# A change to a kernel

A Trainium2 kernel in raw Bass. Each change is traced through the code before it is run; then its result is given, and at the end why.

## The inputs

From the reference program:

~~~python
D_MODEL = 1024
BATCH = 1
SEQ = 512
DEPTH = 1
GLA_HEADS = 4
GLA_DK = 64
GLA_DV = 128
GLA_LOWRANK = 16
GLA_GATE_NORM = 16.0
GLA_CHUNK = 64
SWA_HEADS = 8
SWA_KV_HEADS = 2
SWA_HD = 64
WINDOW = 128
ROPE_THETA = 500000.0
ROPE_DIMS = SWA_HD // 4
N_GROUPS = 4
EXPERTS_PER_GROUP = 8
TOP_K_IN_GROUP = 2
D_EXPERT = 256
EPS = 1e-6
GLA_WIDTH = GLA_HEADS * GLA_DV
SWA_WIDTH = SWA_HEADS * SWA_HD
MIX_WIDTH = GLA_WIDTH + SWA_WIDTH
IN_SIZES = (GLA_HEADS * GLA_DK,
            GLA_HEADS * GLA_DK,
            GLA_WIDTH,
            GLA_WIDTH,
            GLA_LOWRANK,
            SWA_WIDTH,
            SWA_KV_HEADS * SWA_HD,
            SWA_KV_HEADS * SWA_HD)
IN_WIDTH = sum(IN_SIZES)
kernel_name = "hymba_gla_swa_sink_hier_moe_adaln"
_drawn_inputs = setup_inputs
def setup_inputs(seed: int = 0) -> dict:
    key = jax.random.key(seed)
    ks = jax.random.split(key, 24)
    D, L = D_MODEL, DEPTH
    nrm = lambda k, shape, s: jax.random.normal(k, shape, jnp.float32) * s
    return {
        "x": nrm(ks[0], (BATCH, SEQ, D), 1.0),
        "c": nrm(ks[1], (BATCH, D), 1.0),
        "positions": (jnp.arange(SEQ, dtype=jnp.int32)[None, :]
                      + jax.random.randint(ks[2], (BATCH, 1), 0, 1024, dtype=jnp.int32)),
        "ada_w": nrm(ks[3], (L, D, 6 * D), D ** -0.5),
        "ada_b": nrm(ks[4], (L, 6 * D), 0.02),
        "norm_mix_g": 1.0 + nrm(ks[5], (L, D), 0.02),
        "w_in": nrm(ks[6], (L, D, IN_WIDTH), D ** -0.5),
        "gla_w_a2": nrm(ks[7], (L, GLA_LOWRANK, GLA_HEADS * GLA_DK), GLA_LOWRANK ** -0.5),
        "gla_b_a2": nrm(ks[8], (L, GLA_HEADS * GLA_DK), 0.02),
        "gla_norm_g": 1.0 + nrm(ks[9], (L, GLA_HEADS, GLA_DV), 0.02),
        "swa_sinks": nrm(ks[10], (L, SWA_HEADS), 0.5),
        "w_out": nrm(ks[11], (L, MIX_WIDTH, D), MIX_WIDTH ** -0.5),
        "norm_ffn_g": 1.0 + nrm(ks[12], (L, D), 0.02),
        "w_grp": nrm(ks[13], (L, D, N_GROUPS), D ** -0.5),
        "b_grp": nrm(ks[14], (L, N_GROUPS), 0.01),
        "w_exp": nrm(ks[15], (L, D, N_GROUPS * EXPERTS_PER_GROUP), D ** -0.5),
        "b_exp": nrm(ks[16], (L, N_GROUPS * EXPERTS_PER_GROUP), 0.01),
        "w_gate": nrm(ks[17], (L, N_GROUPS, EXPERTS_PER_GROUP, D, D_EXPERT), D ** -0.5),
        "w_up": nrm(ks[18], (L, N_GROUPS, EXPERTS_PER_GROUP, D, D_EXPERT), D ** -0.5),
        "w_down": nrm(ks[19], (L, N_GROUPS, EXPERTS_PER_GROUP, D_EXPERT, D), D_EXPERT ** -0.5),
        "final_norm_g": 1.0 + nrm(ks[20], (D,), 0.02),
    }
def setup_inputs(seed=0):
    import zlib
    import numpy as np
    out = dict(_drawn_inputs(seed))
    spreads = {}
    factors = {'gla_b_a2': 5.789,
     'gla_norm_g': 7.24,
     'swa_sinks': 17.935,
     'b_grp': 20.055,
     'b_exp': 20.404,
     'final_norm_g': 9.08,
     'norm_ffn_g': 4.301}
    for name, (base, spread) in spreads.items():
        noise = np.random.default_rng([zlib.crc32(name.encode()), seed]).standard_normal(out[name].shape)
        drawn = base * np.exp(spread * noise) if base else spread * noise
        out[name] = __import__('jax').numpy.asarray(drawn.astype(out[name].dtype))
    for name, factor in factors.items():
        out[name] = (out[name] * factor).astype(out[name].dtype)
    return out
~~~

## The kernel

This version passes the check below. Parts that the changes do not touch are left out, as marked.

~~~python
from contextlib import ExitStack
import numpy as np
import concourse.bass as bass
from concourse import mybir
P = 128
SEQ, D = 512, 1024
NB = SEQ // P
KD = D // P
GH, DK, DV, RANK = 4, 64, 128, 16
CHUNK = 64
SH, SKV, HD = 8, 2, 64
ROPE = HD // 4
# ... lines 13 to 15 left out
NE = NG * EPG
F = 256
FC = F // P
# ... lines 19 to 24 left out
WIN = CSV + SKV * HD
CHUNKS = [(CA, CA + 512), (CA + 512, WIN), (CQ, CV), (CV, CG), (CG, CA)]
NCH = len(CHUNKS)
PARTS = [1, 0, 2, 4, 3, 5]
PC = 512
NPC = 2 * len(PARTS)
KH = KD // 2
TILE = 64
DEEP = SEQ // TILE - 1
ROWS = SEQ
# ... lines 35 to 42 stand in the diff
AX = mybir.AxisListType.X
def _projected(n, first, second, mods=()):
    last = n + 1 == NB
    return ([first, ("gla_decay", n), ("probs_turn", n), second, *mods, ("gla_operands", n)] +
            ([] if last else [("attn_turn", n + 1)]) + [("attn_value", n), ("gla_scores", n)] +
            ([("gate_scale", 0), ("mix_turn", 0)] if last else [("attn_score", n + 1)]) + [("gla_output", n)] +
# ... lines 49 to 70 left out
def layer_kernel(nc, x, c, positions, ada_w, ada_b, norm_mix_g, w_in, gla_w_a2, gla_b_a2, gla_norm_g,
                 swa_sinks, w_out, norm_ffn_g, w_grp, b_grp, w_exp, b_exp, w_gate, w_up, w_down,
                 final_norm_g, out):
    h_rows = nc.dram_tensor("h_rows", [2 * SEQ, D], F32, kind="Internal").ap()
    y_rows = nc.dram_tensor("y_rows", [2 * SEQ, D], F32, kind="Internal").ap()
    table = nc.dram_tensor("pair_table", [ROWS * NE, 1], I32, kind="Internal").ap()
    with ExitStack() as ctx:
        def sb(name, shape, dt=F32):
            return ctx.enter_context(nc.sbuf_tensor(name, shape, dt))
        def sem(name):
            return ctx.enter_context(nc.semaphore(name))
        CW = [hi - lo for lo, hi in CHUNKS]
        ring = sb("ring", [P, KD * WIN])
# ... lines 84 to 90 left out
        wide = sb("wide", [P, KD * D])
# ... lines 92 to 98 left out
        hreg = sb("hreg", [P, KD * SEQ])
# ... lines 100 to 117 left out
        gkT = shared(2, 2048, 256).rearrange("p (h t) -> p h t", h=2)
        aT = shared(2, 2304, 512).rearrange("p (h t) -> p h t", h=GH)
# ... lines 120 to 128 stand in the diff
        skT = sb("skT", [P, SKV, NB, P])
        lowT = sb("lowT", [32, SEQ])
        wa2 = sb("wa2", [RANK + 1, GH * DK])
        fin_g = amp_f
        gt_fh = gt_f[:, 0:D // 2]
# ... lines 134 to 154 left out
        ps = [ctx.enter_context(nc.psum_tensor(f"ps{i}", [P, 512], F32)) for i in range(8)]
# ... lines 156 to 197 left out
        squares2, mean2, rstd2, h_ready = (
            sem(n) for n in ('squares2', 'mean2', 'rstd2', 'h_ready'))
        h_st0, h_st1, h_st2, h_st3 = (
            sem(n) for n in ('h_st0', 'h_st1', 'h_st2', 'h_st3'))
        h_turned, h_col = (
            sem(n) for n in ('h_turned', 'h_col'))
        logits_ready, logits_read, pairs_marked, places_ready = (
            sem(n) for n in ('logits_ready', 'logits_read', 'pairs_marked', 'places_ready'))
        slot_ready, router_step, router_exps, table_set = (
# ... lines 207 to 218 stand in the diff
            sem(n) for n in ('scat0', 'scat1', 'scat2', 'scat3'))
        e_turned, e_tokens_dve, e_tokens_act, e_gate_up = (
            sem(n) for n in ('e_turned', 'e_tokens_dve', 'e_tokens_act', 'e_gate_up'))
        e_silu, e_act, e_act_turned, e_act_copied = (
# ... lines 223 to 231 stand in the diff
            sem(n) for n in ('y_in3', 'y1_added', 'y2_added', 'y_squared'))
        y_mean, y_rstd, ynorm, out_done = (
# ... lines 234 to 237 left out
        x_v = x.rearrange("a (b p) d -> (a b) p d", p=P)
        out_v = out.rearrange("a (b p) d -> (a b) p d", p=P)
# ... lines 240 to 252 stand in the diff
        scat = [scat0, scat1, scat2, scat3]
        hb = hreg[:, 0:2 * D].rearrange("p (a d) -> p a d", a=2)
        hcT = hreg[:, 2 * D:3 * D].rearrange("p (k t) -> p k t", k=KD)
        rt = hreg[:, 3 * D:4 * D]
        mixT = [ring[:, at_c[0] + i * D:at_c[0] + (i + 1) * D].rearrange("p (k t) -> p k t", k=KD) for i in range(2)]
        sq2t = ring[:, at_c[0] + 2 * D:at_c[0] + 3 * D]
# ... lines 259 to 268 left out
        pair_i = sb("pair_i", [P, 2 * NB], I32)
        halves = sb("halves", [P, 1])
        nths = rt[:, 924:924 + XT]
        depths = rt[:, 940:940 + DEEP]
        extra_i = rt[:, 948:949].bitcast(I32)
        xtile_i = rt[:, 950:950 + 2 * XT].bitcast(I32).rearrange("p (a n) -> p a n", a=2)
# ... lines 275 to 282 stand in the diff
        def take(n):
            EOFF[0] += n
# ... lines 285 to 291 stand in the diff
        xmask = take(XT * NE).rearrange("p (t n) -> p t n", t=XT)
        xdeep = take(DEEP * NE).rearrange("p (n m) -> p n m", n=NE)
        assert EOFF[0] <= NB * WIN
        padt = shared(1, 2048, ROWS * NE // P // 2).bitcast(I32)
        mo_t = shared(0, 3 * D, D)
        y_sb = [[ring[:, (2 * b + r) * D:(2 * b + r + 1) * D] for r in range(2)] for b in range(NB)]
# ... lines 298 to 311 left out
        def _(sp):
# ... lines 313 to 345 left out
            win(4)
            piece(11)
# ... lines 348 to 411 stand in the diff
                        .then_inc(y_in[r][b], 16)
            for b in range(NB):
# ... lines 414 to 419 left out
        def _(pool):
# ... lines 421 to 469 left out
            pool.dma_start(table.rearrange("(p a n) o -> p a (n o)", p=P, a=2),
                           padt.unsqueeze(1).broadcast_to([P, 2, ROWS * NE // P // 2])).then_inc(table_out, 16)
            for st in MIXER_ORDER:
# ... lines 473 to 476 left out
                elif st[0] == "places":
# ... lines 478 to 481 left out
                    for i in (b, NB + b):
                        pool.indirect_dma_start(
                            out=table, out_offset=bass.IndirectOffsetOnAxis(ap=slot_i[:, i:i + 1], axis=0),
                            in_=pair_i[:, i:i + 1], in_offset=None).then_inc(ids_out, 16)
                elif st == ("out_proj", 3, 0):
                    pool.wait_ge(mix_copied, 2 * NB)
                    for i in range(2):
                        pool.memset(hg[i], 0.0).then_inc(hg_init, 1)
                    pool.iota(depths, pattern=[[TILE, DEEP]], base=TILE, channel_multiplier=0, **imp)\
# ... lines 491 to 502 stand in the diff
            last_half = pool.to_reg(4 * SEQ - 1)
            def hold():
                pool.sem_inc(dma_let, 1)
            def gather(from_ids, into, done):
                pool.indirect_dma_start(out=into, out_offset=None, in_=h_rows,
                                        in_offset=bass.IndirectOffsetOnAxis(ap=from_ids, axis=0),
                                        bounds_check=last_row, oob_is_err=False).then_inc(done, 16)
            def scatter(at, src, done):
# ... lines 511 to 563 stand in the diff
        @block.scalar
        def _(act):
# ... lines 566 to 599 left out
            for st in MIXER_ORDER:
                kind = st[0]
                if kind in ("proj", "mod"):
# ... lines 603 to 610 left out
                    else:
                        i = st[1]
                        part, cols = PARTS[i // 2], slice((i % 2) * PC, (i % 2 + 1) * PC)
# ... lines 614 to 616 left out
                        if part == 5:
                            rows = slice((i % 2) * TILE, (i % 2 + 1) * TILE)
                            act.activation(gt_fh[rows, :], ps[bank_of(st)][rows, :], ACT.Copy).then_inc(turn_free, 1)
                        else:
                            act.activation(dst[:, cols], ps[bank_of(st)][:, :], ACT.Copy).then_inc(turn_free, 1)
                elif kind == "low_turn":
                    act.wait_ge(low_turned, 1)
                    act.activation(lowT[0:RANK, :], ps[7][0:RANK, :], ACT.Copy).then_inc(low_ready, 1)
# ... lines 625 to 635 left out
                elif kind == "attn_turn":
# ... lines 637 to 640 left out
                    for kv in range(SKV):
                        for half in range(2):
                            act.activation(skT[half * HD:(half + 1) * HD, kv, n, :], ps[4][kv * HD:(kv + 1) * HD, 0:P],
                                           ACT.Copy).then_inc(attn_copied, 1)
# ... lines 645 to 652 left out
                elif kind == "probs_turn":
                    n = st[1]
                    for i in range(1, 4, 2):
                        act.wait_ge(probs_turned, 4 * n + i + 1)
                        if n == 0:
                            act.activation(probsT[:, 2 * i:2 * i + 2, 1, :],
                                           ps[3 + i][:, :].rearrange("p (h c q) -> p h c q", h=2, c=2)[:, :, 1, :],
                                           ACT.Copy).then_inc(probs_copied, 1)
                        else:
                            act.activation(probsT[:, 2 * i:2 * i + 2, :, :],
                                           ps[3 + i][:, :].rearrange("p (h c q) -> p h c q", h=2, c=2),
                                           ACT.Copy).then_inc(probs_copied, 1)
# ... lines 665 to 687 left out
                elif kind == "gate":
                    b = st[1]
                    act.wait_ge(turn_free, TURN[("proj", 4, b)] + 1)
                    act.activation(proj[:, b, CG:CA], proj[:, b, CG:CA], ACT.Silu).then_inc(gate_ready, 1)
# ... lines 692 to 696 left out
                elif kind == "out_proj":
                    b, i = st[1:]
                    cols = slice(512 * i, 512 * (i + 1))
                    act.wait_ge(x1_done, 2 * b + i + 1)
                    act.activation(sq2t[:, cols], xres[:, b, cols], ACT.Square, scale=D ** -0.5,
# ... lines 702 to 707 stand in the diff
                                       ACT.Copy).then_inc(h_col, 1)
                elif kind == "gla_output":
# ... lines 710 to 713 left out
                    act.activation(osq, ps[2][:, :], ACT.Square).then_inc(gla_squared, 1)
            act.wait_ge(router_step, 1)
# ... lines 716 to 721 stand in the diff
                    .then_inc(e_tokens_act, 1)
            def silu(e, u):
                act.wait_ge(e_gate_up, e + 1)
                act.activation(sg[u % 2], ps[2 + u % 2][0:TILE, 0:F], ACT.Silu).then_inc(e_silu, 1)
            def hidden(e, u):
# ... lines 727 to 756 stand in the diff
                for i in range(2):
                    cols = slice(512 * i, 512 * (i + 1))
                    act.wait_ge(y2_added, 2 * b + i + 1)
                    act.activation(y_sb[b][0][:, cols], xres[:, b, cols], ACT.Square, scale=D ** -0.5,
                                   accum_out=ssq[:, 8 + 4 * i + b:9 + 4 * i + b]).then_inc(y_squared, 1)
        @block.vector
        def _(dve):
            links = [0]
            def link(ins):
                links[0] += 1
                ins.then_inc(chain, 1)
                dve.wait_ge(chain, links[0])
# ... lines 769 to 773 left out
            def piece(i):
# ... lines 775 to 780 left out
                for k in range(KD):
# ... lines 782 to 790 left out
                    else:
                        dve.wait_ge(ada_rows, KD * n + k - 1)
                        dve.scalar_tensor_tensor(out=to, in0=w, scalar=csil[:, k:k + 1], in1=to,
                                                 op0=ALU.mult, op1=ALU.add).then_inc(ada_rows, 1)
                dve.wait_ge(brow_in, 16 * (n + 1))
                dve.wait_ge(ada_rows, KD * n + KD - 1)
                dve.tensor_tensor(a[0:1, :], a[0:1, :], brow, ALU.add).then_inc(bias_added, 1)
                dve.wait_ge(ada_rows, KD * (n + 1))
                dve.wait_ge(bias_added, n + 1)
                dve.tensor_tensor(a, a, acc2, ALU.add).then_inc(acc_ready, 1)
            piece(0)
            dve.wait_ge(ssq_ready, NB)
            dve.tensor_scalar(ssq[:, 0:NB], ssq[:, 0:NB], 1.0 / D, EPS, ALU.mult, ALU.add).then_inc(mean1_ready, 1)
            for half in range(2):
# ... lines 805 to 814 left out
                dve.scalar_tensor_tensor(out=mcol[:, 3, cols], in0=mcol[:, 0, cols], scalar=1.0, in1=mcol[:, 2, cols],
                                         op0=ALU.add, op1=ALU.mult).then_inc(col_vec, 1)
                dve.wait_ge(col_vec, half + 1)
                for k in (4 * half, 4 * half + 2):
                    dve.wait_ge(x_turned, k + 1)
                    dve.tensor_scalar(hT[:, k, :], ps[X_BANK[k]][:, :], mcol[:, 3, k:k + 1], mcol[:, 1, k:k + 1],
                                      ALU.mult, ALU.add).then_inc(h_dve, 1)
# ... lines 822 to 836 left out
            dve.tensor_scalar(ang[:, 1, :], ang[:, 1, :], float(np.pi / 2), None, ALU.add).then_inc(ang_ready, 1)
# ... lines 838 to 850 left out
            for st in MIXER_ORDER:
# ... lines 852 to 946 left out
                elif kind == "gla_scores":
# ... lines 948 to 955 left out
                    for h in range(GH):
                        dve.scalar_tensor_tensor(out=state[CHUNK:P, h, :], in0=state[0:CHUNK, h, :],
                                                 scalar=dec[0:CHUNK, 2 * h:2 * h + 1], in1=kv[0:CHUNK, h, :],
                                                 op0=ALU.mult, op1=ALU.add).then_inc(gla_state, 1)
# ... lines 960 to 971 left out
                elif kind == "out_proj":
# ... lines 973 to 978 left out
                    dve.tensor_tensor(xres[:, b, cols], xres[:, b, cols], t, ALU.add).then_inc(x1_done, 1)
                elif kind == "norm2":
                    b = st[1]
                    dve.wait_ge(squares2, 2 * b + 2)
                    dve.scalar_tensor_tensor(out=ssq[:, 8 + b:9 + b], in0=ssq[:, 8 + b:9 + b], scalar=EPS,
# ... lines 984 to 990 stand in the diff
                        link(dve.scalar_tensor_tensor(out=hb[:, b % 2, cols], in0=xres[:, b, cols],
                                                      scalar=rstd[:, 8 + b:9 + b], in1=amp_f[:, cols],
                                                      op0=ALU.mult, op1=ALU.mult))
                        dve.tensor_tensor(hb[:, b % 2, cols], hb[:, b % 2, cols], sh_f[:, cols], ALU.add)\
                            .then_inc(h_ready, 1)
                elif kind == "router":
                    b = st[1]
                    dve.wait_ge(logits_ready, b + 1)
                    dve.tensor_tensor(lg[:, b, :], ps[0][:, 0:NR], br[:, :], ALU.add).then_inc(logits_read, 1)
# ... lines 1000 to 1011 left out
                    dve.tensor_tensor(cnt[:, b, :], oh1[:, b, :], oh2[:, b, :], ALU.add).then_inc(pairs_marked, 1)
                elif kind == "places":
# ... lines 1014 to 1019 left out
                    place = rt[:, 40:48].rearrange("p (r b) -> p b r", r=2)[:, b, :]
# ... lines 1021 to 1023 left out
                elif kind == "gla_output":
# ... lines 1025 to 1027 left out
                    for h in range(GH):
                        dve.scalar_tensor_tensor(out=state[0:CHUNK, h, :], in0=state[CHUNK:P, h, :],
                                                 scalar=dec[CHUNK:P, 2 * h + 1:2 * h + 2], in1=kv[CHUNK:P, h, :],
                                                 op0=ALU.mult, op1=ALU.add).then_inc(gla_state, 1)
# ... lines 1032 to 1045 left out
            dve.wait_ge(hg_init, 4)
            link(dve.tensor_tensor(xdeep, ps[2][:, 0:NE].unsqueeze(2).broadcast_to([P, NE, DEEP]),
                                   depths.unsqueeze(1).broadcast_to([P, NE, DEEP]), ALU.is_gt))
            dve.tensor_reduce(more, xdeep, AX, ALU.add).then_inc(router_step, 1)
            dve.wait_ge(router_step, 3)
            link(dve.tensor_tensor_scan(runs, ones[:, 0:NE], more, 0.0, ALU.mult, ALU.add))
            link(dve.tensor_copy(extra_i, runs[:, NE - 1:NE]))
# ... lines 1053 to 1058 stand in the diff
            link(dve.tensor_scalar(xcol[:, 3, :], xcol[:, 2, :], float(TILE * NE), float(TILE * NE),
                                   ALU.mult, ALU.add))
            link(dve.tensor_copy(xtile_i[:, 0, :], xcol[:, 0, :]))
            dve.tensor_copy(xtile_i[:, 1, :], xcol[:, 3, :]).then_inc(extra_ready, 1)
# ... lines 1063 to 1068 left out
            def turn(n, i):
                dve.wait_ge(e_turned, n + 1)
                dve.tensor_copy(heT[i][:, 0:4, :], ps[0][:, :].rearrange("p (k t) -> p k t", k=4))\
                    .then_inc(e_tokens_dve, 1)
# ... lines 1073 to 1111 stand in the diff
                for i in range(2):
                    cols = slice(512 * i, 512 * (i + 1))
                    dve.scalar_tensor_tensor(out=y1[:, cols], in0=y1[:, cols], scalar=topw[:, 0, b:b + 1],
                                             in1=xres[:, b, cols], op0=ALU.mult, op1=ALU.add).then_inc(y1_added, 1)
                for i in range(2):
# ... lines 1117 to 1120 left out
                    dve.scalar_tensor_tensor(out=xres[:, b, cols], in0=y2[:, cols], scalar=topw[:, 1, b:b + 1],
                                             in1=y1[:, cols], op0=ALU.mult, op1=ALU.add).then_inc(y2_added, 1)
            def finish(b):
                dve.wait_ge(y_squared, 2 * b + 2)
                dve.scalar_tensor_tensor(out=ssq[:, 8 + b:9 + b], in0=ssq[:, 8 + b:9 + b], scalar=EPS,
                                         in1=ssq[:, 12 + b:13 + b], op0=ALU.add, op1=ALU.add).then_inc(y_mean, 1)
# ... lines 1127 to 1139 left out
        def _(pe):
# ... lines 1141 to 1180 left out
            for st in MIXER_ORDER:
# ... lines 1182 to 1326 left out
                elif kind == "h_turn":
# ... lines 1328 to 1331 left out
                    for i in range(2):
                        pe.wait_ge(h_ready, 2 * b + i + 1)
# ... lines 1334 to 1336 left out
                        mm.then_inc(h_turned, 1)
# ... lines 1338 to 1352 left out
                elif kind == "places":
# ... lines 1354 to 1359 left out
                    here = ps[place_bank(b)][:, 0:NE]
                    for a in range(b):
                        pe.matmul(here, ones[:, :], cnt[:, a, :], start=a == 0, stop=False)
                    pe.matmul(here, ustrict[:, :], cnt[:, b, :], start=b == 0, stop=True).then_inc(places_ready, 1)
# ... lines 1364 to 1369 left out
            def turn_tile(src, done):
                for i in range(2):
                    for k in range(4 * i, 4 * i + 4):
                        rows = src.rearrange("t (p k) -> t k p", k=KD)[:, k, :]
                        mm = pe.transpose(ps[i][:, (k % 4) * P:(k % 4 + 1) * P], rows, ident[:, :])
                mm.then_inc(done, 1)
            def gate_up(bank, w, hx, done):
                for k in range(KD):
                    pe.matmul(ps[bank][0:TILE, 0:F], hx[:, k, :], wg_sb[w][:, k, :], start=k == 0, stop=k == KD - 1)
                    mm = pe.matmul(ps[bank][TILE:P, 0:F], hx[:, k, :], wu_sb[w][:, k, :], start=k == 0,
                                   stop=k == KD - 1)
                mm.then_inc(done, 1)
            def turn_hidden(bank, a, done):
                for f in range(FC):
                    mm = pe.transpose(ps[bank][:, f * TILE:(f + 1) * TILE], a[:, f * P:(f + 1) * P],
                                      ident[0:TILE, 0:TILE])
                mm.then_inc(done, 1)
            def down_tile(bank, w, a, done):
                for f in range(FC):
                    for i in range(2):
# ... lines 1390 to 1452 stand in the diff
def kernel(**inputs):
    import concourse.bacc as bacc
# ... lines 1455 to 1465 left out
~~~

## The check

Each version is built for the chip and then run in the instruction-level simulator with its race detector on. The run must end, and the outputs must be finite and agree with the reference within bounds. A version can fail by a data race, a semaphore race, a deadlock, NaN or inf, wrong values, a read of memory that it has not written, or a refusal by the build. The simulator fills memory that was never written with NaN and refuses most reads of bytes that still belong to an earlier tile.

## Change 1, to the kernel above

~~~diff
--- before.py
+++ after.py
@@ -35,8 +35,10 @@
 XT = 2 * SEQ // TILE - 1
 PAD = 8192
 BIG = 1.0e30
-SLOTS = 4
-NP = NE // 2
+SLOTS = 5
+OUTS = 4
+NT = NE + 1
+NP = (NT + 1) // 2
 F32, I32, U32 = mybir.dt.float32, mybir.dt.int32, mybir.dt.uint32
 ALU = mybir.AluOpType
 ACT = mybir.ActivationFunctionType
@@ -120,9 +122,9 @@
         state = shared(2, 2816, 512).rearrange("p (h v) -> p h v", h=GH)
         kdec = shared(2, 3328, 256)
         osq = shared(2, 3584, 512)
-        gt_a = sb("gt_a", [P, D])
+        early = sb("early", [P, 2 * D])
+        gt_a, sh_f = early[:, 0:D], early[:, D:2 * D]
         amp_f = sb("amp_f", [P, D])
-        sh_f = sb("sh_f", [P, D])
         gt_f = sb("gt_f", [P, D])
         gla_g = sb("gla_g", [P, GH * DV])
         sqT = sb("sqT", [P, 4, P])
@@ -207,12 +209,12 @@
             sem(n) for n in ('slot_ready', 'router_step', 'router_exps', 'table_set'))
         table_out, ids_out, tab_in, extra_ready = (
             sem(n) for n in ('table_out', 'ids_out', 'tab_in', 'extra_ready'))
-        w_in0, w_in1, w_in2, w_in3 = (
-            sem(n) for n in ('w_in0', 'w_in1', 'w_in2', 'w_in3'))
-        wd_in0, wd_in1, wd_in2, wd_in3 = (
-            sem(n) for n in ('wd_in0', 'wd_in1', 'wd_in2', 'wd_in3'))
-        hg_init, ids_ready, idx_ready, pair_ready = (
-            sem(n) for n in ('hg_init', 'ids_ready', 'idx_ready', 'pair_ready'))
+        w_in0, w_in1, w_in2, w_in3, w_in4 = (
+            sem(n) for n in ('w_in0', 'w_in1', 'w_in2', 'w_in3', 'w_in4'))
+        wd_in0, wd_in1, wd_in2, wd_in3, wd_in4 = (
+            sem(n) for n in ('wd_in0', 'wd_in1', 'wd_in2', 'wd_in3', 'wd_in4'))
+        hg_init, ids_ready, xids_in, xidx_ready = (
+            sem(n) for n in ('hg_init', 'ids_ready', 'xids_in', 'xidx_ready'))
         dma_let, gath0, gath1 = (
             sem(n) for n in ('dma_let', 'gath0', 'gath1'))
         scat0, scat1, scat2, scat3 = (
@@ -223,9 +225,8 @@
             sem(n) for n in ('e_silu', 'e_act', 'e_act_turned', 'e_act_copied'))
         e_down, e_out = (
             sem(n) for n in ('e_down', 'e_out'))
-        ov_ids, ov_idx, ov_free, ov_done = (
-            sem(n) for n in ('ov_ids', 'ov_idx', 'ov_free', 'ov_done'))
-        pe_let = sem('pe_let')
+        ov_free, ov_done, pe_let = (
+            sem(n) for n in ('ov_free', 'ov_done', 'pe_let'))
         fg_in, y_in0, y_in1, y_in2 = (
             sem(n) for n in ('fg_in', 'y_in0', 'y_in1', 'y_in2'))
         y_in3, y1_added, y2_added, y_squared = (
@@ -240,13 +241,15 @@
         gate_v = w_gate.rearrange("l g e (p k) f -> (l g e) p (k f)", k=KD)
         up_v = w_up.rearrange("l g e (p k) f -> (l g e) p (k f)", k=KD)
         down_v = w_down.rearrange("l g e (k p) d -> (l g e) p k d", p=P)
-        SLOT = 2 * KD * F + FC * D
-        slot = [ring[:, i * SLOT:(i + 1) * SLOT] for i in range(3)] + [wide[:, 0:SLOT]]
-        wg_sb = [t[:, 0:KD * F].rearrange("p (k f) -> p k f", k=KD) for t in slot]
-        wu_sb = [t[:, KD * F:2 * KD * F].rearrange("p (k f) -> p k f", k=KD) for t in slot]
-        wd_sb = [t[:, 2 * KD * F:SLOT].rearrange("p (k d) -> p k d", k=FC) for t in slot]
-        w_sem = [w_in0, w_in1, w_in2, w_in3]
-        wd_sem = [wd_in0, wd_in1, wd_in2, wd_in3]
+        PART = KD * F
+        part = [[ring[:, (3 * i + a) * PART:(3 * i + a + 1) * PART] for a in range(3)] for i in range(3)]
+        part += [[wide[:, a * PART:(a + 1) * PART] for a in range(3)]]
+        part += [[hreg[:, 0:PART], early[:, :], wide[:, 3 * PART:4 * PART]]]
+        wg_sb = [t[0].rearrange("p (k f) -> p k f", k=KD) for t in part]
+        wu_sb = [t[1].rearrange("p (k f) -> p k f", k=KD) for t in part]
+        wd_sb = [t[2].rearrange("p (k d) -> p k d", k=FC) for t in part]
+        w_sem = [w_in0, w_in1, w_in2, w_in3, w_in4]
+        wd_sem = [wd_in0, wd_in1, wd_in2, wd_in3, wd_in4]
         h_stored = [h_st0, h_st1, h_st2, h_st3]
         gath = [gath0, gath1]
         y_halves = y_rows.rearrange("r (a d) -> (r a) d", a=2)
@@ -275,8 +278,7 @@
         ids = rt[:, 640:640 + NE].bitcast(I32)
         scat_ids = rt[:, 672:672 + NE].bitcast(I32)
         gath_ids = rt[:, 704:704 + NP].bitcast(I32)
-        now = rt[:, 720:726].bitcast(I32)
-        xids = rt[:, 726:728].bitcast(I32)
+        xids = rt[:, 724:726].bitcast(I32)
         xrun = rt[:, 736:736 + 4 * NE].rearrange("p (a n) -> p a n", a=4)
         xcol = rt[:, 864:864 + 4 * XT].rearrange("p (a n) -> p a n", a=4)
         EOFF = [0]
@@ -285,7 +287,7 @@
             return pflat[:, EOFF[0] - n:EOFF[0]]
         hg = [take(D) for i in range(2)]
         heT = [take(KD * P).rearrange("p (k t) -> p k t", k=KD) for i in range(2)]
-        eo = [take(D // 2) for i in range(SLOTS)]
+        eo = [take(D // 2) for i in range(OUTS)]
         sg = [take(F)[TILE:P, :] for i in range(2)]
         eact = [take(F)[0:TILE, :] for i in range(2)]
         eactT = [take(FC * TILE).rearrange("p (c t) -> p c t", c=FC) for i in range(2)]
@@ -348,64 +350,59 @@
             sp.wait_ge(turn_ready, TURN[("mod", NPC - 1)] + 1)
             sp.dma_start(wout_sb, w_out_v).then_inc(wout_in, 16)
             def gates(e, u):
-                sp.dma_start(slot[u][:, 0:KD * F], gate_v[e]).then_inc(w_sem[u], 16)
-                sp.dma_start(slot[u][:, KD * F:2 * KD * F], up_v[e]).then_inc(w_sem[u], 16)
-            def expert(e, u):
-                gates(e, u)
+                sp.dma_start(part[u][0], gate_v[e]).then_inc(w_sem[u], 16)
+                sp.dma_start(part[u][1], up_v[e]).then_inc(w_sem[u], 16)
+            def downs(e, u):
                 sp.dma_start(wd_sb[u], down_v[e]).then_inc(wd_sem[u], 16)
-            def store_h(b):
-                sp.wait_ge(h_ready, 2 * (b + 1))
-                for r in range(2):
-                    sp.dma_start(h_rows[r * SEQ + b * P:r * SEQ + (b + 1) * P, :], hb[:, b % 2, :])\
-                        .then_inc(h_stored[b], 16)
+            def places_of(e, at, n):
+                with nc.allow_non_contiguous_dma("one id a place"):
+                    for a in range(2):
+                        sp.dma_start(xids[a * TILE:(a + 1) * TILE, 0:1],
+                                     table[bass.ds(at, TILE * NE), :]
+                                     .rearrange("(q e) o -> q (e o)", e=NE)[:, bass.ds(e, 1)]).then_inc(xids_in, 16)
             sp.wait_ge(turn_ready, len(TURN))
-            expert(0, 0)
-            store_h(0)
+            gates(0, 0)
+            downs(0, 0)
             sp.wait_ge(gate_scaled, NB)
-            expert(1, 1)
-            for b in range(1, NB):
-                store_h(b)
+            gates(1, 1)
+            downs(1, 1)
             sp.wait_ge(out_proj_done, 2 * NB)
             sp.wait_ge(squares2, 2 * NB)
             sp.wait_ge(x1_done, 2 * NB)
-            expert(2, 2)
+            for e in range(2, 4):
+                gates(e, e)
+                downs(e, e)
+            sp.wait_ge(h_ready, 2 * NB)
+            sp.wait_ge(h_turned, 2 * NB)
+            for b in range(NB):
+                sp.wait_ge(h_stored[b], 16)
+            gates(4, 4)
+            downs(4, 4)
+            sp.wait_ge(extra_ready, 1)
+            first = sp.value_load(xtile_i[0:1, 0, 0:1], min_val=0, max_val=NE - 1)
+            first_at = sp.value_load(xtile_i[0:1, 1, 0:1], min_val=0, max_val=DEEP * TILE * NE)
             sp.wait_ge(ids_out, 16 * 2 * NB)
-            for a in range(2):
-                sp.dma_start(ids[a * TILE:(a + 1) * TILE, :],
-                             table[0:TILE * NE, :].rearrange("(q e) o -> q (e o)", e=NE)).then_inc(tab_in, 16)
-            sp.wait_ge(gath[1], 16)
-            expert(3, 3)
-            def refill(j):
-                for u in range(SLOTS):
-                    e = SLOTS * j + u
-                    sp.wait_ge(e_gate_up, SLOTS * (j - 1) + u + 1)
-                    gates(e, u)
-                    sp.wait_ge(e_down, SLOTS * (j - 1) + u + 1)
-                    sp.dma_start(wd_sb[u], down_v[e]).then_inc(wd_sem[u], 16)
-            with sp.Fori(1, NE // SLOTS) as j:
-                refill(j)
-            sp.wait_ge(extra_ready, 1)
+            places_of(first, first_at, 0)
+            for n in range(SLOTS, NT):
+                sp.wait_ge(e_gate_up, n - SLOTS + 1)
+                gates(n if n < NE else first, n % SLOTS)
+                sp.wait_ge(e_down, n - SLOTS + 1)
+                downs(n if n < NE else first, n % SLOTS)
             extra = sp.value_load(extra_i[0:1, 0:1], min_val=0, max_val=XT)
-            with sp.If(extra > 0):
-                sp.wait_ge(e_down, NE - SLOTS + 1)
+            with sp.If(extra > 1):
+                sp.wait_ge(e_down, NT)
                 sp.sem_inc(ov_free, 1)
-                with sp.Fori(0, extra) as m:
+                with sp.Fori(1, extra) as m:
                     e = sp.value_load(xtile_i[0:1, 0, bass.ds(m, 1)], min_val=0, max_val=NE - 1)
                     at = sp.value_load(xtile_i[0:1, 1, bass.ds(m, 1)], min_val=0, max_val=DEEP * TILE * NE)
-                    sp.wait_ge(ov_free, m + 1)
-                    sp.dma_start(slot[0][:, 0:KD * F], gate_v[e]).then_inc(w_sem[0], 16)
-                    sp.dma_start(slot[0][:, KD * F:2 * KD * F], up_v[e]).then_inc(w_sem[0], 16)
-                    sp.dma_start(wd_sb[0], down_v[e]).then_inc(wd_sem[0], 16)
-                    with nc.allow_non_contiguous_dma("one id a place"):
-                        for a in range(2):
-                            sp.dma_start(xids[a * TILE:(a + 1) * TILE, 0:1],
-                                         table[bass.ds(at, TILE * NE), :]
-                                         .rearrange("(q e) o -> q (e o)", e=NE)[:, bass.ds(e, 1)])\
-                                .then_inc(ov_ids, 16)
-                sp.wait_ge(ov_free, extra + 1)
+                    sp.wait_ge(ov_free, m + 0)
+                    gates(e, NT % SLOTS)
+                    downs(e, NT % SLOTS)
+                    places_of(e, at, m)
+                sp.wait_ge(ov_free, extra + 0)
                 sp.sem_inc(ov_done, 1)
-            for i in range(4):
-                sp.wait_ge(scat[i], 16 * (NE // 4))
+            for i in range(OUTS):
+                sp.wait_ge(scat[i], 16 * len(range(i, NT, OUTS)))
             for b in range(NB):
                 for r in range(2):
                     sp.dma_start(y_sb[b][r], y_rows[r * SEQ + b * P:r * SEQ + (b + 1) * P, :])\
@@ -491,12 +488,12 @@
                         .then_inc(hg_init, 1)
                     pool.iota(nths, pattern=[[1, XT]], base=0, channel_multiplier=0, **imp).then_inc(hg_init, 1)
             for b in range(NB):
-                pool.wait_ge(h_stored[b], 2 * 16)
+                pool.wait_ge(h_stored[b], 16)
             pool.wait_ge(hg_init, 4)
             pool.wait_ge(tab_in, 2 * 16)
             pairs = ids.rearrange("p (n a) -> p a n", a=2)
             for a in range(2):
-                pool.tensor_copy(gath_ids[a * TILE:(a + 1) * TILE, :], pairs[a * TILE:(a + 1) * TILE, a, :])\
+                pool.tensor_copy(gath_ids[a * TILE:(a + 1) * TILE, 0:NE // 2], pairs[a * TILE:(a + 1) * TILE, a, :])\
                     .then_inc(ids_ready, 1)
             pool.wait_ge(ids_ready, 2)
             last_row = pool.to_reg(2 * SEQ - 1)
@@ -511,53 +508,45 @@
                 pool.indirect_dma_start(out=y_halves, out_offset=bass.IndirectOffsetOnAxis(ap=at, axis=0),
                                         in_=src, in_offset=None, bounds_check=last_half, oob_is_err=False)\
                     .then_inc(done, 16)
-            for i in range(2):
-                gather(gath_ids[:, i:i + 1], hg[i], gath[i])
+            def gather_pair(n):
+                if n >= 2:
+                    pool.wait_ge(e_turned, n - 1)
+                if n < NE // 2:
+                    gather(gath_ids[:, n:n + 1], hg[n % 2], gath[n % 2])
+                else:
+                    pool.wait_ge(xids_in, 2 * 16)
+                    pool.tensor_scalar(xids[:, 1:2], xids[:, 0:1], 2.0, halves[:, 0:1], ALU.mult, ALU.add)\
+                        .then_inc(xidx_ready, 1)
+                    gather(xids[0:TILE, 0:1], hg[n % 2][0:TILE, :], gath[n % 2])
+            for n in range(2):
+                gather_pair(n)
             pool.tensor_scalar(scat_ids, ids, 2.0, halves[:, 0:1], ALU.mult, ALU.add).then_inc(ids_ready, 1)
+            gather_pair(2)
             pool.wait_ge(ids_ready, 3)
-            def pair_ahead(n, i):
-                there = n if isinstance(n, int) else pool.snap(n + 0)
-                pool.wait_ge(e_turned, n - 1)
-                pool.tensor_copy(now[:, 4 + i:5 + i], gath_ids[:, bass.ds(there, 1)]).then_inc(idx_ready, 1)
-                pool.wait_ge(idx_ready, n - 1)
-                hold()
-                gather(now[:, 4 + i:5 + i], hg[i], gath[i])
-            def give(e, u, j, first):
-                here = e if isinstance(e, int) else pool.snap(e + 0)
-                if not first:
-                    pool.wait_ge(scat[u], 16 * j)
-                    hold()
-                pool.tensor_copy(now[:, u:u + 1], scat_ids[:, bass.ds(here, 1)]).then_inc(pair_ready, 1)
-                pool.wait_ge(pair_ready, e + 1)
-                pool.wait_ge(e_out, e + 1)
-                hold()
-                scatter(now[:, u:u + 1], eo[u], scat[u])
-            def group(j, first=False, last=False):
-                for u in range(SLOTS):
-                    if u % 2 == 0 and not last:
-                        pair_ahead(2 * j + 2 + u // 2, u // 2)
-                    give(SLOTS * j + u, u, j, first)
-            group(0, first=True)
-            with pool.Fori(1, NE // SLOTS - 1) as j:
-                group(j)
-            group(NE // SLOTS - 1, last=True)
+            for n in range(NT):
+                if n % 2 == 0 and n // 2 + 3 < NP:
+                    gather_pair(n // 2 + 3)
+                if n == NE:
+                    pool.wait_ge(xidx_ready, 1)
+                pool.wait_ge(e_out, n + 1)
+                scatter(scat_ids[:, n:n + 1] if n < NE else xids[:, 1:2], eo[n % OUTS], scat[n % OUTS])
             pool.wait_ge(extra_ready, 1)
             extra = pool.value_load(extra_i[0:1, 0:1], min_val=0, max_val=XT)
-            with pool.If(extra > 0):
-                for i in range(4):
-                    pool.wait_ge(scat[i], 16 * (NE // 4))
-                with pool.Fori(0, extra) as m:
-                    pool.wait_ge(ov_ids, (m + 1) * 32)
+            with pool.If(extra > 1):
+                for i in range(OUTS):
+                    pool.wait_ge(scat[i], 16 * len(range(i, NT, OUTS)))
+                with pool.Fori(1, extra) as m:
+                    pool.wait_ge(xids_in, (m + 1) * 32)
                     hold()
                     pool.tensor_scalar(xids[:, 1:2], xids[:, 0:1], 2.0, halves[:, 0:1], ALU.mult, ALU.add)\
-                        .then_inc(ov_idx, 1)
-                    pool.wait_ge(ov_idx, m + 1)
+                        .then_inc(xidx_ready, 1)
+                    pool.wait_ge(xidx_ready, m + 1)
                     hold()
-                    gather(xids[0:TILE, 0:1], hg[0][0:TILE, :], gath[0])
-                    pool.wait_ge(e_out, m + NE + 1)
+                    gather(xids[0:TILE, 0:1], hg[NP % 2][0:TILE, :], gath[NP % 2])
+                    pool.wait_ge(e_out, m + NT)
                     hold()
-                    scatter(xids[:, 1:2], eo[0], scat[0])
-                    pool.wait_ge(scat[0], (m + NE // SLOTS + 1) * 16)
+                    scatter(xids[:, 1:2], eo[NT % OUTS], scat[NT % OUTS])
+                    pool.wait_ge(scat[NT % OUTS], (m + len(range(NT % OUTS, NT, OUTS))) * 16)
                     pool.sem_inc(ov_free, 1)
             for b in range(NB):
                 power(8 + b, 1, y_mean, b + 1, y_rstd)
@@ -702,6 +691,9 @@
                                    accum_out=ssq[:, 8 + 4 * i + b:9 + 4 * i + b]).then_inc(squares2, 1)
                 elif kind == "h_turn":
                     b = st[1]
+                    act.wait_ge(h_ready, 2 * (b + 1))
+                    act.dma_start(h_rows.rearrange("(r t) d -> t r d", r=2)[b * P:(b + 1) * P, :, :],
+                                  hb[:, b % 2, :].unsqueeze(1).broadcast_to([P, 2, D])).then_inc(h_stored[b], 16)
                     for i in range(2):
                         act.wait_ge(h_turned, 2 * b + i + 1)
                         act.activation(hcT[:, 4 * i:4 * i + 4, :], ps[i][:, :].rearrange("p (k t) -> p k t", k=4),
@@ -716,6 +708,10 @@
             act.activation(rt[:, 0:16], rt[:, 0:16], ACT.Exp).then_inc(router_exps, 1)
             act.wait_ge(router_step, 2)
             act.activation(rt[:, 32:36], rt[:, 32:36], ACT.Exp).then_inc(router_exps, 1)
+            act.wait_ge(ids_out, 16 * 2 * NB)
+            for a in range(2):
+                act.dma_start(ids[a * TILE:(a + 1) * TILE, :],
+                              table[0:TILE * NE, :].rearrange("(q e) o -> q (e o)", e=NE)).then_inc(tab_in, 16)
             def turn(n, i):
                 act.wait_ge(e_turned, n + 1)
                 act.activation(heT[i][:, 4:8, :], ps[1][:, :].rearrange("p (k t) -> p k t", k=4), ACT.Copy)\
@@ -727,30 +723,19 @@
                 act.wait_ge(e_act_turned, e + 1)
                 act.activation(eactT[u % 2], ps[6 + u % 2][:, 0:FC * TILE].rearrange("p (c t) -> p c t", c=FC),
                                ACT.Copy).then_inc(e_act_copied, 1)
-            def group(j, last=False):
-                for u in range(SLOTS):
-                    e = SLOTS * j + u
-                    silu(e, u)
-                    if u % 2 and not (last and u == SLOTS - 1):
-                        turn(2 * j + (u + 1) // 2, (u + 1) // 2 % 2)
-                    hidden(e, u)
             turn(0, 0)
-            group(0)
-            with act.Fori(1, NE // SLOTS - 1) as j:
-                group(j)
-            group(NE // SLOTS - 1, last=True)
+            for n in range(NT):
+                silu(n, n)
+                if n % 2 and (n + 1) // 2 < NP:
+                    turn((n + 1) // 2, (n + 1) // 2 % 2)
+                hidden(n, n)
             act.wait_ge(extra_ready, 1)
             extra = act.value_load(extra_i[0:1, 0:1], min_val=0, max_val=XT)
-            with act.If(extra > 0):
-                with act.Fori(0, extra) as m:
-                    act.wait_ge(e_turned, m + NP + 1)
-                    act.activation(heT[0][:, 4:8, 0:TILE], ps[1][:, :].rearrange("p (k t) -> p k t", k=4)[:, :, 0:TILE],
-                                   ACT.Copy).then_inc(e_tokens_act, 1)
-                    act.wait_ge(e_gate_up, m + NE + 1)
-                    act.activation(sg[0], ps[2][0:TILE, 0:F], ACT.Silu).then_inc(e_silu, 1)
-                    act.wait_ge(e_act_turned, m + NE + 1)
-                    act.activation(eactT[0], ps[6][:, 0:FC * TILE].rearrange("p (c t) -> p c t", c=FC), ACT.Copy)\
-                        .then_inc(e_act_copied, 1)
+            with act.If(extra > 1):
+                with act.Fori(1, extra) as m:
+                    turn(m + NP - 1, NP % 2)
+                    silu(m + NT - 1, NT)
+                    hidden(m + NT - 1, NT)
             act.wait_ge(h_ready, 2 * NB)
             act.dma_start(fin_g[:, :], final_norm_g.unsqueeze(0).broadcast_to([P, D])).then_inc(fg_in, 16)
             for b in range(NB):
@@ -984,7 +969,7 @@
                                              in1=ssq[:, 12 + b:13 + b], op0=ALU.add, op1=ALU.add).then_inc(mean2, 1)
                     dve.wait_ge(rstd2, b + 1)
                     if b >= 2:
-                        dve.wait_ge(h_stored[b - 2], 2 * 16)
+                        dve.wait_ge(h_stored[b - 2], 16)
                         dve.wait_ge(h_turned, 2 * (b - 1))
                     for i in range(2):
                         cols = slice(512 * i, 512 * (i + 1))
@@ -1053,6 +1038,7 @@
             link(dve.tensor_tensor(xmask, runs.unsqueeze(1).broadcast_to([P, XT, NE]),
                                    nths.unsqueeze(2).broadcast_to([P, XT, NE]), ALU.is_le))
             link(dve.tensor_reduce(xcol[:, 0, :], xmask, AX, ALU.add))
+            link(dve.tensor_scalar(xcol[:, 0, :], xcol[:, 0, :], float(NE - 1), None, ALU.min))
             link(dve.tensor_tensor(xmask, xmask, more.unsqueeze(1).broadcast_to([P, XT, NE]), ALU.mult))
             link(dve.tensor_reduce(xcol[:, 1, :], xmask, AX, ALU.add))
             link(dve.tensor_tensor(xcol[:, 2, :], nths, xcol[:, 1, :], ALU.subtract))
@@ -1073,39 +1059,26 @@
             def product(e, u):
                 dve.wait_ge(e_silu, e + 1)
                 dve.tensor_tensor(eact[u % 2], sg[u % 2], ps[2 + u % 2][TILE:P, 0:F], ALU.mult).then_inc(e_act, 1)
-            def give(e, u, j, first):
-                dve.wait_ge(e_down, e + 1)
-                if not first:
-                    dve.wait_ge(scat[u], 16 * j)
-                dve.tensor_tensor(eo[u], ps[4 + u % 2][:, :], gt_fh, ALU.mult).then_inc(e_out, 1)
-            def group(j, first=False, last=False):
-                for u in range(SLOTS):
-                    e = SLOTS * j + u
-                    product(e, u)
-                    if u % 2 and not (last and u == SLOTS - 1):
-                        turn(2 * j + (u + 1) // 2, (u + 1) // 2 % 2)
-                    if u:
-                        give(e - 1, u - 1, j, first)
-                    elif not first:
-                        give(e - 1, SLOTS - 1, j - 1, isinstance(j, int) and j == 1)
+            def give(n, i, used):
+                dve.wait_ge(e_down, n + 1)
+                if used:
+                    dve.wait_ge(scat[i], 16 * used)
+                dve.tensor_tensor(eo[i], ps[4 + n % 2][:, :], gt_fh, ALU.mult).then_inc(e_out, 1)
             turn(0, 0)
-            group(0, first=True)
-            group(1)
-            with dve.Fori(2, NE // SLOTS - 1) as j:
-                group(j)
-            group(NE // SLOTS - 1, last=True)
-            give(NE - 1, SLOTS - 1, NE // SLOTS - 1, False)
+            for n in range(NT):
+                product(n, n)
+                if n % 2 and (n + 1) // 2 < NP:
+                    turn((n + 1) // 2, (n + 1) // 2 % 2)
+                if n:
+                    give(n - 1, (n - 1) % OUTS, (n - 1) // OUTS)
+            give(NE, NE % OUTS, NE // OUTS)
             extra = dve.value_load(extra_i[0:1, 0:1], min_val=0, max_val=XT)
-            with dve.If(extra > 0):
-                with dve.Fori(0, extra) as m:
-                    dve.wait_ge(e_turned, m + NP + 1)
-                    dve.tensor_copy(heT[0][:, 0:4, 0:TILE],
-                                    ps[0][:, :].rearrange("p (k t) -> p k t", k=4)[:, :, 0:TILE])\
-                        .then_inc(e_tokens_dve, 1)
-                    dve.wait_ge(e_silu, m + NE + 1)
-                    dve.tensor_tensor(eact[0], sg[0], ps[2][TILE:P, 0:F], ALU.mult).then_inc(e_act, 1)
-                    dve.wait_ge(e_down, m + NE + 1)
-                    dve.tensor_tensor(eo[0], ps[4][:, :], gt_fh, ALU.mult).then_inc(e_out, 1)
+            with dve.If(extra > 1):
+                with dve.Fori(1, extra) as m:
+                    turn(m + NP - 1, NP % 2)
+                    product(m + NT - 1, NT)
+                    dve.wait_ge(e_down, m + NT)
+                    dve.tensor_tensor(eo[NT % OUTS], ps[4 + NT % 2][:, :], gt_fh, ALU.mult).then_inc(e_out, 1)
             def add_experts(b):
                 y1, y2 = y_sb[b]
                 dve.wait_ge(y_in[0][b], 16)
@@ -1390,63 +1363,50 @@
                         mm = pe.matmul(ps[bank][i * TILE:(i + 1) * TILE, :], a[:, f, :],
                                        wd_sb[w][:, f, 512 * i:512 * (i + 1)], start=f == 0, stop=f == FC - 1)
                 mm.then_inc(done, 1)
-            def turn(n, i, j):
-                pe.wait_ge(gath[i], 16 * (j + 1))
+            def turn(n, i, landed):
+                pe.wait_ge(gath[i], 16 * landed)
                 turn_tile(hg[i], e_turned)
-            def down(e, u, j, first):
-                pe.wait_ge(e_act_copied, e + 1)
-                pe.wait_ge(wd_sem[u], 16 * (j + 1))
-                if not (first and u < 2):
-                    pe.wait_ge(e_out, e - 1)
-                down_tile(4 + u % 2, u, eactT[u % 2], e_down)
-            def hidden(e, u):
-                pe.wait_ge(e_act, e + 1)
-                pe.sem_inc(pe_let, 1)
-                turn_hidden(6 + u % 2, eact[u % 2], e_act_turned)
-            def group(j, first=False, last=False):
-                for u in range(SLOTS):
-                    e = SLOTS * j + u
-                    if u % 2 == 0:
-                        pe.wait_ge(e_tokens_act, 2 * j + u // 2 + 1)
-                        pe.wait_ge(e_tokens_dve, 2 * j + u // 2 + 1)
-                    pe.wait_ge(w_sem[u], 32 * (j + 1))
-                    if not (first and u < 2):
-                        pe.wait_ge(e_act, e - 1)
-                    gate_up(2 + u % 2, u, heT[u // 2][:, :, (u % 2) * TILE:(u % 2 + 1) * TILE], e_gate_up)
-                    if u == 1:
-                        turn(2 * j + 1, 1, j)
-                    elif u == 3 and not last:
-                        turn(2 * j + 2, 0, j + 1)
-                    if u:
-                        down(e - 1, u - 1, j, first)
-                    elif not first:
-                        down(e - 1, SLOTS - 1, j - 1, False)
-                    hidden(e, u)
+            def down(n):
+                pe.wait_ge(e_act_copied, n + 1)
+                pe.wait_ge(wd_sem[n % SLOTS], 16 * (n // SLOTS + 1))
+                if n >= 2:
+                    pe.wait_ge(e_out, n - 1)
+                down_tile(4 + n % 2, n % SLOTS, eactT[n % 2], e_down)
             pe.wait_ge(slot_ready, NB)
             pe.wait_ge(router_step, 3)
-            turn(0, 0, 0)
-            group(0, first=True)
-            with pe.Fori(1, NE // SLOTS - 1) as j:
-                group(j)
-            group(NE // SLOTS - 1, last=True)
-            down(NE - 1, SLOTS - 1, NE // SLOTS - 1, False)
+            turn(0, 0, 1)
+            for n in range(NT):
+                if n % 2 == 0:
+                    pe.wait_ge(e_tokens_act, n // 2 + 1)
+                    pe.wait_ge(e_tokens_dve, n // 2 + 1)
+                pe.wait_ge(w_sem[n % SLOTS], 32 * (n // SLOTS + 1))
+                if n >= 2:
+                    pe.wait_ge(e_act, n - 1)
+                gate_up(2 + n % 2, n % SLOTS, heT[n // 2 % 2][:, :, (n % 2) * TILE:(n % 2 + 1) * TILE], e_gate_up)
+                if n % 2 and (n + 1) // 2 < NP:
+                    turn((n + 1) // 2, (n + 1) // 2 % 2, (n + 1) // 4 + 1)
+                if n:
+                    down(n - 1)
+                pe.wait_ge(e_act, n + 1)
+                turn_hidden(6 + n % 2, eact[n % 2], e_act_turned)
+            down(NE)
             pe.wait_ge(extra_ready, 1)
             extra = pe.value_load(extra_i[0:1, 0:1], min_val=0, max_val=XT)
-            with pe.If(extra > 0):
-                pe.wait_ge(e_out, NE)
-                with pe.Fori(0, extra) as m:
-                    pe.wait_ge(gath[0], (m + NP // 2 + 1) * 16)
-                    turn_tile(hg[0], e_turned)
-                    pe.wait_ge(e_tokens_act, m + NP + 1)
-                    pe.wait_ge(e_tokens_dve, m + NP + 1)
-                    pe.wait_ge(w_sem[0], (m + NE // SLOTS + 1) * 32)
-                    gate_up(2, 0, heT[0][:, :, 0:TILE], e_gate_up)
-                    pe.wait_ge(e_act, m + NE + 1)
+            with pe.If(extra > 1):
+                pe.wait_ge(e_out, NT)
+                s, i = NT % SLOTS, NT % 2
+                with pe.Fori(1, extra) as m:
+                    turn(NP, NP % 2, m + len(range(NP % 2, NP, 2)))
+                    pe.wait_ge(e_tokens_act, m + NP)
+                    pe.wait_ge(e_tokens_dve, m + NP)
+                    pe.wait_ge(w_sem[s], (m + len(range(s, NT, SLOTS))) * 32)
+                    gate_up(2 + i, s, heT[NP % 2][:, :, 0:TILE], e_gate_up)
+                    pe.wait_ge(e_act, m + NT)
                     pe.sem_inc(pe_let, 1)
-                    turn_hidden(6, eact[0], e_act_turned)
-                    pe.wait_ge(e_act_copied, m + NE + 1)
-                    pe.wait_ge(wd_sem[0], (m + NE // SLOTS + 1) * 16)
-                    down_tile(4, 0, eactT[0], e_down)
+                    turn_hidden(6 + i, eact[i], e_act_turned)
+                    pe.wait_ge(e_act_copied, m + NT)
+                    pe.wait_ge(wd_sem[s], (m + len(range(s, NT, SLOTS))) * 16)
+                    down_tile(4 + i, s, eactT[i], e_down)
 _INS = ["x", "c", "positions", "ada_w", "ada_b", "norm_mix_g", "w_in", "gla_w_a2", "gla_b_a2", "gla_norm_g",
         "swa_sinks", "w_out", "norm_ffn_g", "w_grp", "b_grp", "w_exp", "b_exp", "w_gate", "w_up", "w_down",
         "final_norm_g"]
~~~

### Trace

1. The diff in order.
- Constants: SLOTS 5, OUTS 4, NT=33, NP=17 (NE=4*8=32).
- `early` replaces gt_a and sh_f.
- Semaphores: w_in4, wd_in4, xids_in, xidx_ready come in; idx_ready, pair_ready, ov_ids, ov_idx go.
- `part` replaces `slot`; slot 4 takes hreg, early and wide.
- `now` goes; xids moves to rt 724:726.
- SP: five loads, `places_of`, unrolled refills, overflow from m=1.
- Pool: static gathers and scatters.
- ACT: h_rows store, the ids loads, unrolled experts.
- DVE: h_stored at 16, a min clamp, unrolled experts.
- PE: unrolled experts, overflow on other slots and banks.

2. Space. PART=8*256=2048. The ring parts end at 9*2048=18432, the old 3*6144. `wide` has 8192 columns and the new last part ends at 8192. hreg has 4096; part[4][0] is 0:2048, exactly hb; hcT starts at 2048 and rt at 3072. `early` is 2048 wide, as gt_a plus sh_f were. Four semaphores come and four go. In rt, gath_ids 704:721 clears xids at 724, and xrun starts at 736.

3. Does slot 4 overwrite live data? hb is read by the ACT store and the PE transposes: SP waits `h_turned, 2 * NB` and each `h_stored[b], 16`. sh_f is read by the norm2 add that raises h_ready, waited at 8. gt_a is a mixer gate, and SP has waited gate_scaled, out_proj_done and x1_done. The weight loads come after all of these.

4. Slot 3 (wide 0:6144) formerly waited for gath[1]; now it waits only for out_proj_done, squares2 and x1_done. wout_sb's declaration is left out. If it fills `wide`, as its size D*D/128=8192 suggests, its readers are the out_proj matmuls, covered by out_proj_done=8. Whether an omitted line uses `wide` later is not shown; no printed line does.

5. The store. `h_rows.rearrange("(r t) d -> t r d")[b*128:...]` against hb with a repeated middle dimension: both copies are written by one DMA, and only the source repeats, which the Trainium skill's DMA page allows. Partition is dim 0. One DMA gives 16, and the waits in DVE, SP and Pool all ask for 16. Can ACT block? It waits h_ready 2(b+1), which DVE raises from norm2(b). That needs h_stored[b-2], issued in ACT's h_turn(b-2), and h_turned 2(b-1), raised by the PE at the same list entry. No cycle appears.

6. The ids load on ACT waits ids_out at 128, the full total of eight scatters, so no partial count is read. Pool waits tab_in 32. Pool's table scatters do not depend on ACT's later work.

7. The always-run tile 32. With no overflow, more=0, so for nths=0 the mask sums to 32 and the clamp gives 31. xcol[2]=0, so at=64*32=2048. The table slice 2048:4096 is then padding for expert 31, provided the padded table holds PAD=8192. The gather bound is 1023 and the scatter bound 2047, both with `oob_is_err=False`, so nothing moves. hg[0] keeps rows of the even pairs up to 14, or its memset, and is finite. With overflow, the clamp leaves valid experts alone. The maximum at=7*2048=14336 plus 2048 gives 16384, the table's size. `first` is loaded after extra_ready, which follows the xtile_i copies.

8. Gather counts. gather_pair(0), (1), then (2) waiting e_turned 1; at n=0, pair 3 waits e_turned 2; at n=26, pair 16 waits 15, meaning turn(14) has read hg[0]. n=28 and later adds none. PE turns: n=1 gives pair 1, landed 1; n=3 pair 2, landed 2; n=5 pair 3, landed 2; n=31 pair 16, landed 32//4+1=9. gath[0] receives pairs 0,2,...,16, which is 9. gath[1] receives 8.

9. Weight counts. n=5 reloads slot 0 after e_gate_up 1 and e_down 1, and PE waits 32*2 and 16*2. n=17 is slot 2, fourth use: 128 and 64. n=32 is slot 2, seventh use; SP waits e_gate_up 28, which is expert 27 in the same slot. A load into a slot is never issued before the previous count was consumed, so increments do not mix.

10. Can Pool's waits ahead of scatters lock? At n=2k it waits e_turned k+2, from PE trip 2k+1. That PE trip needs e_act 2k and, earlier, e_act 2k+1 for hidden(2k). DVE reaches product(2k) after give(2k-2), which needs the scatter of tile 2k-6. Pool has issued scatters through 2k-1. At k=1, PE reaches turn(2) with no scatter needed. At k=13, tile 20 is needed and 25 is already issued. No cycle. SP at n needs e_down n-4, and PE needs only load n-1 by then.

11. Output buffers. give(4) waits scat[0]=16; give(30) uses eo[2], waits 112 for tiles 2..26 (seven); give(32) waits scat[0]=128, eight tiles 0..28. Scatter 32 waits e_out 33. Final SP waits are 144 for eo[0] and 128 for the rest, which equals the increments.

12. PE banks. gate_up(n) into 2+n%2 waits e_act n-1, so product(n-2) has read it, and product follows silu. ps[0..1] is rewritten by turn(k) in trip 2k-1, after the token waits k in trip 2k-2. heT[k%2] is rewritten after e_turned k+1, which PE raises behind gate_up(2k-1); the Trainium skill states that PE matmuls complete in order. down(n) waits e_out n-1. turn_hidden(n) follows down(n-1), and an e_act_copied wait for n-2 came before it.

13. Overflow, m=1: slot 3 has had range(3,33,5)=6 loads, so PE waits 7*32 and 7*16. gath[1] waits 9*16; e_tokens 18; e_gate_up, e_act, e_act_turned 34; e_out 34; scat[1]=(1+8)*16. Banks 3, 7 and 5 and eo[1], sg[1], eactT[1] match across ACT, DVE and PE. ov_free is 1 from SP and +1 a trip, ending at extra. xids_in 64, xidx_ready 2. All agree.

14. Is xids reuse ordered? For tile 32, Pool's `tensor_scalar(xids[:, 1:2], xids[:, 0:1]...)` reads column 0, and its gather does not wait for xidx_ready. SP rewrites column 0 for m=1 after e_down 33. The gather's read is covered by gath, turn and down. The tensor_scalar read has Pool's queue order before the gather and scatters, and the Trainium skill warns that Pool queue order is no barrier between its cores. Does another wait cover it? `pool.wait_ge(xidx_ready, 1)` stands only before scatter 32, whose completion SP does not require. So the doubt is real, but only under `extra > 1`. About 32 pairs fall to an expert on average against 64 places, so two overflow tiles are possible but not likely; the router scale cannot settle it. Scatter's read of column 1 is covered by the scat waits before the loop.

15. y_sb loads into ring 0:8192 follow every scatter, hence every down; in overflow they also follow ov_free=extra. pe_let and dma_let increments have no printed waits, so their removal from static code takes no count away.

16. Weighing. Nothing certain fails. The riskiest new accesses are the loads into slot 4, closed by the h_turned and h_stored waits, and slot 3's earlier load, closed by out_proj_done as far as printed. The remaining possible fault is the xids race under two or more overflow tiles. The forecast is a pass.

Verdict before the run: it passes the check (chance of passing: 80 in 100).

### Result

The version passed the check.

## Why change 1 passed

A near version deadlocked:

~~~text
DeadlockException: Deadlock detected!
simulate(): machine quiescent with 7 timeline(s) still parked — deadlock:
  The program has branches, so an instruction said to be still to come may never run.
  Core 0: DVE is stuck at I-1990 (EventSemaphore, just before kernel.py:975): h_st0 (Sem183) is 16 and must be >= 32. Everything found on this core that adds to it has run; ACT I-999 (DMACopy, kernel.py:694) is the last in program order.
  Core 0: SP is stuck at I-142 (EventSemaphore, just before kernel.py:353): out_proj_done (Sem177) is 7 and must be >= 8. PE I-3260 (Matmult, kernel.py:1296) would add 1, but comes 17 instructions after I-3241, where PE is stuck.
[cut]
~~~

From that version to this one:

~~~diff
--- before.py
+++ after.py
@@ -382,4 +382,5 @@
             first = sp.value_load(xtile_i[0:1, 0, 0:1], min_val=0, max_val=NE - 1)
             first_at = sp.value_load(xtile_i[0:1, 1, 0:1], min_val=0, max_val=DEEP * TILE * NE)
+            sp.wait_ge(ids_out, 16 * 2 * NB)
             places_of(first, first_at, 0)
             for n in range(SLOTS, NT):
@@ -969,5 +970,5 @@
                     dve.wait_ge(rstd2, b + 1)
                     if b >= 2:
-                        dve.wait_ge(h_stored[b - 2], 2 * 16)
+                        dve.wait_ge(h_stored[b - 2], 16)
                         dve.wait_ge(h_turned, 2 * (b - 1))
                     for i in range(2):
~~~

The easiest place to break was the h-row store. One `act.dma_start` now writes both copies, because its source is `hb[:, b % 2, :].unsqueeze(1).broadcast_to([P, 2, D])`. So `h_stored[b]` ends at 16, where the old SP loop issued two DMAs and reached 32. The rule comes from the code and the message: a wait must not exceed the sum of the increments issued.

Three consumers need the new total: SP and Pool with `wait_ge(h_stored[b], 16)`, and DVE in `norm2` with `dve.wait_ge(h_stored[b - 2], 16)`. Of these three waits, the near version kept `2 * 16` in the DVE wait alone. It also lacked SP's `sp.wait_ge(ids_out, 16 * 2 * NB)` before `places_of`; an added wait cannot lift a deadlock, so that line is a separate repair, which orders SP's read of `table` after Pool's scatters into it. Its message says DVE had `h_st0` at 16 and needed 32, with everything that adds to it already run, the ACT DMACopy last. SP was parked too, at `out_proj_done` 7 of 8, because PE was stuck 17 instructions before the Matmult that adds the last one; PE likely waited on work behind the parked DVE.

With 16, norm2(2)'s wait on `h_stored[0]` needs only the store that ACT issues in `h_turn` of block 0, which itself waits for `h_ready` 2. The other wait under `b >= 2`, `h_turned` 2, comes from the same block's PE transposes. No cycle remains. The store's destination names each element once; only its source repeats, which the DMA page of the Trainium skill allows.

On a chip. No chip run of this version is shown, and a pass in the simulator leaves that open.

The trace in hindsight. The forecast was right. Step 5 decided it: one DMA gives 16, DVE, SP and Pool all ask for 16, and the norm2 and h_turn waits form no cycle. Step 10 has one wrong count: "PE needs only load n-1 by then". `e_down` n-4 comes from `down(n-5)` in PE trip n-4, so load n-4 is enough; its conclusion stands. Step 4 rested on left-out lines for what `wide` holds, and step 14 guessed how likely two overflow tiles are. The pass settles the counts on the path the test took. No printed line shows that `extra > 1` was taken, so step 14's doubt about `tensor_scalar` reading `xids` column 0 before SP rewrites it stays open (not run); the passing version has it.

To carry over. When two DMAs on one semaphore are merged into one, recompute its final value and check every wait on it, on every engine, against that value.
